# Two-layer stack: recurrence, attention, chunked state, FFN, gated per-layer input

A Trainium2 kernel in raw Bass, and a series of changes to it. Each change is traced through the code, then its result is given.

The kernel keeps 1056 tokens feature-major in `x` as eight 128-row tiles and works through them in three token tiles of 352 columns. The sync engine streams weight blocks into the two slots of `raw`, and GpSimd splits each block into a `float32r` high part in `wh` and a remainder in `wl`. TensorE forms every dense product from three matmuls over the high and low parts of weights and activations, accumulating in the eight PSUM banks. The scalar engine applies activation functions and writes the high copies such as `xh` and `hh`, while the vector engine multiplies into the two slots of `tmpb`, writes the low parts such as `xl` and `hl`, and adds results to `x`. Counting semaphores that only rise order all of this, also between instructions of one engine.

## The inputs

The reference program's inputs, by name, type and shape:

~~~text
x_prompt: float32 [1, 1024, 1024]
x_sample: float32 [1, 32, 1024]
cache_a_conv: float32 [1, 1, 3, 512]
state_a_h: float32 [1, 1, 512]
cache_b_k: float32 [1, 1, 128, 2, 64]
cache_b_v: float32 [1, 1, 128, 2, 64]
cache_c_conv: float32 [1, 1, 3, 1024]
state_c_C: float32 [1, 1, 4, 256, 256]
state_c_n: float32 [1, 1, 4, 256]
state_c_m: float32 [1, 1, 4]
p_prompt: float32 [2, 1, 1024, 256]
p_sample: float32 [2, 1, 32, 256]
norm_mix_g: float32 [2, 1024]
norm_ffn_g: float32 [2, 1024]
final_g: float32 [1024]
ab_w_in: float32 [1, 1024, 1792]
ab_conv_w: float32 [1, 4, 512]
ab_conv_b: float32 [1, 512]
ab_w_r: float32 [1, 8, 64, 64]
ab_b_r: float32 [1, 512]
ab_w_i: float32 [1, 8, 64, 64]
ab_b_i: float32 [1, 512]
ab_lambda: float32 [1, 512]
ab_sinks: float32 [1, 8]
ab_w_out: float32 [1, 1024, 1024]
c_w_in: float32 [1, 1024, 3080]
c_b_gate: float32 [1, 8]
c_conv_w: float32 [1, 4, 1024]
c_conv_b: float32 [1, 1024]
c_w_q: float32 [1, 256, 4, 4]
c_w_k: float32 [1, 256, 4, 4]
c_norm_g: float32 [1, 1024]
c_w_out: float32 [1, 1024, 1024]
ffn_w_in: float32 [2, 1024, 5632]
ffn_w_out: float32 [2, 2816, 1024]
ple_w_proj: float32 [2, 256, 1024]
ple_w_gate: float32 [2, 1024, 1024]
~~~

## The kernel

This version passes the check below. Parts that the changes do not touch are left out, as marked.

~~~python
from contextlib import ExitStack, contextmanager
import numpy as np
import concourse.bass as bass
from concourse import mybir
F32 = mybir.dt.float32
F32R = mybir.dt.float32r
ALU = mybir.AluOpType
ACT = mybir.ActivationFunctionType
AX = mybir.AxisListType
ds = bass.ds
P = 128
D = 1024
KT = D // P
TP, TS = 1024, 32
TOK = TP + TS
NT = 3
TW = TOK // NT
LAST = TP - 2 * TW
EPS = 1e-6
NEG = -1e30
AT = 4
UA = 3 + TP + 3 + TS
CA = UA - 3
SA = TP + 3
HD = 64
SLOTS = 11
NQ = 9
CH = 9
H = 4
HC = 256
UC = 3 + TP + 3 + P
CC = UC - 3
F_TILES = 22
FCH = F_TILES // 2
SLOPE = [2.0 ** -(h + 1) for h in range(8)]
# ... lines 36 to 47 left out
NBLK = B1_PLE + B_PLE
NW = 4
NRAW = 2
VEC = {}
# ... lines 52 to 57 left out
NVEC = (_at + 7) // 8 * 8
assert B1_VO % NW in (0, 2)
class Steps:
    def __init__(self, eng, sem):
        self.eng, self.sem, self.base, self.n = eng, sem, 0, 0
    def mark(self, ins):
        ins.then_inc(self.sem, 1)
        self.n += 1
    def wait(self):
        self.eng.wait_ge(self.sem, self.base + self.n)
    def __call__(self, ins):
        self.mark(ins)
        self.wait()
    @contextmanager
    def loop(self, first, end, marks):
        base, n = self.base, self.n
        with self.eng.Fori(first, end) as i:
            self.base, self.n = base + n + (i - first) * marks, 0
            yield i
            assert self.n == marks, (self.n, marks)
        self.base, self.n = base + n + (end - first) * marks, 0
def build(nc, I, O):
    with ExitStack() as ctx:
        base = (nc.sbuf_base + 31) // 32 * 32
        def at(name, off, shape, dt=F32):
            return nc.alloc_sbuf_tensor_at(name, shape, dt, offset=base + 4 * off, align_bytes=4)
        def sem(name):
            return ctx.enter_context(nc.semaphore(name))
# ... lines 86 to 88 left out
        XP = KT * TOK + 96
# ... lines 90 to 156 left out
        assert c + 13760 <= m + 14784
        iq = at("iq", m + 14784, [P, H, HC + 1])
        st = at("st", m + 15812, [P, 128])
        rsmall = at("rsmall", m + 15812 + 128, [4, 64])
        ps = ctx.enter_context(nc.psum_tensor("ps", [P, 8, 512], F32))
        def bank(b, n=TW):
            return ps[:, b, 0:n]
        xsave = nc.dram_tensor("xsave", [P, KT, TOK], F32, kind="Internal").ap()
        vod = nc.dram_tensor("vod", [CH, P, 2 * D], F32, kind="Internal").ap()
        raw_landed = [sem(f"raw_landed{i}") for i in range(NRAW)]
        raw_free = sem("raw_free")
        hi_made = sem("hi_made")
        zero_ready = sem("zero_ready")
        block_done = sem("block_done")
        acc_done = sem("acc_done")
        acc_free = sem("acc_free")
        init_done = sem("init_done")
        const_in = sem("const_in")
        m0_in = sem("m0_in")
        lam_abs = sem("lam_abs")
        lam_exp = sem("lam_exp")
        sp_ready = sem("sp_ready")
        aconv_sent = sem("aconv_sent")
        kv_sent = sem("kv_sent")
        ah_kept = sem("ah_kept")
# ... lines 182 to 272 left out
        def vec(name, j=0, n=1):
            return vecs[:, VEC[name] + j:VEC[name] + j + n]
# ... lines 275 to 284 left out
        XLN = {n: KT * NT * j for j, n in enumerate(("mix0", "ffn0", "ple0", "mix1", "ffn1", "ple1"))}
        DA = 24
        def hilo(pe, out, whi, wlo, mhi, mlo, first, last):
            pe.matmul(out, whi, mhi, start=first, stop=False)
            pe.matmul(out, whi, mlo, start=False, stop=False)
            return pe.matmul(out, wlo, mhi, start=False, stop=last)
        @block.sync
        def _(sp):
            with sp.Fori(0, NBLK // NRAW) as i:
                for j in range(NRAW):
                    sp.wait_ge(raw_free, NRAW * i + j + 1)
                    sp.dma_start(raw[:, j, :], I["wstream"][NRAW * i + j]).then_inc(raw_landed[j], 16)
        @block.gpsimd
        def _(pool):
            pool.memset(seeds[:, 0:1], 0.0).then_inc(raw_free, NRAW)
            pool.memset(seeds[:, 1:2], 0.0).then_inc(block_done, NW)
            pool.memset(seeds[:, 2:3], 0.0).then_inc(acc_free, 6)
            pool.memset(seeds[:, 3:4], 0.0).then_inc(down_added, DA)
            pool.memset(seeds[:, 4:5], 0.0).then_inc(silu_done, 2)
            pool.memset(seeds[:, 6:7], 0.0).then_inc(zero_ready, 1)
            zero = seeds[:, 6:7].to_broadcast([P, KT * P])
            pool.wait_ge(zero_ready, 1)
            with pool.Fori(0, NBLK // NW) as i:
                for j in range(NW):
                    r = j % NRAW
                    pool.wait_ge(raw_landed[r], 16 * (NW // NRAW) * i + 16 * (j // NRAW + 1))
                    pool.wait_ge(block_done, NW * i + j + 1)
                    hi = wh[:, j, :, :].rearrange("p k c -> p (k c)")
                    lo = wl[:, j, :, :].rearrange("p k c -> p (k c)")
                    pool.tensor_tensor(hi, raw[:, r, :], zero, ALU.add).then_inc(hi_made, 1)
                    pool.wait_ge(hi_made, NW * i + j + 1)
                    pool.tensor_tensor(lo, raw[:, r, :], hi.bitcast(F32), ALU.subtract).then_inc(raw_free, 1)
        def split_count(b):
            return b + 1 + NRAW
        def done_count(b):
            return b + 1 + NW
        @block.tensor
        def _(pe):
            def norm(ni):
                with pe.Fori(0, NT) as i:
                    pe.wait_ge(rt_ready, 3 * ni + i)
                    for k in range(KT):
                        pe.wait_ge(sq_ready, (3 * ni + i) * KT + k + 1)
                        mm = pe.matmul(bank(6), ones[:, :], tmpa[:, k % 2, :], start=(k == 0), stop=(k == KT - 1))
                        mm.then_inc(ss_done if k == KT - 1 else sq_used, 1)
            def dense(slot, b, free, bank0, xl_at=None):
                pe.wait_ge(raw_free, split_count(b))
                for tt in range(NT):
                    if xl_at is not None:
                        pe.wait_ge(xl_ready, xl_at + KT * (tt + 1))
                    pe.wait_ge(acc_free, free + tt + 1)
                    for k in range(KT):
                        mm = hilo(pe, bank(bank0 + tt), wh[:, slot, k, :], wl[:, slot, k, :],
                                  xh[:, k, tt * TW:(tt + 1) * TW], xl[:, k, tt * TW:(tt + 1) * TW],
                                  k == 0, k == KT - 1)
                    mm.then_inc(acc_done if tt < NT - 1 else block_done, 1)
            def dense_loop(phase, b0, nb, xl_at=None):
                with pe.Fori(0, nb // NW) as i:
                    for j in range(NW):
                        dense((b0 + j) % NW, b0 + NW * i + j, FREE0[phase] - 6 + (NW * i + j) * 3,
                              (OFF[phase] + 3 * j) % 6, xl_at)
            def lru_gates(t):
                pe.wait_ge(uc_ready, t + 1)
                for u in range(6):
                    w, tt = u // 3, u % 3
                    n = 6 * t + u
                    if n >= 2:
                        pe.wait_ge(gate_out, n - 1)
                    pe.matmul(bank(6 + u % 2, 353), lbd[:, w, t, :], uc[:, tt * 353:(tt + 1) * 353],
                              start=True, stop=True).then_inc(gate_done, 1)
            def scores(n, kvh):
                pe.wait_ge(qk_staged, 2 * n + 2)
                if not (isinstance(n, int) and n == 0):
                    pe.wait_ge(s_read, 2 * n + kvh - 1)
                for g in range(4):
                    out = ps[:, 2 * kvh + g // 2, (g % 2) * 256:(g % 2) * 256 + 256]
                    mm = pe.matmul(out, qs[kvh * HD:(kvh + 1) * HD, g, :], ks[kvh * HD:(kvh + 1) * HD, :],
                                   start=True, stop=True)
                mm.then_inc(s_done, 1)
            def attend(n, vslot, nxt):
# ... lines 365 to 388 left out
                mm.then_inc(ot_done, 1)
            def ffn(layer, b0):
                xl_at = XLN[f"ffn{layer}"]
                c0 = FCH * layer
                def up(cx, b, slot0, first=False):
                    for f in range(2):
                        pe.wait_ge(raw_free, split_count(b + 2 * f + 1))
                        for tt in range(NT):
                            pair = 6 * cx + 3 * f + tt
                            if first:
                                pe.wait_ge(xl_ready, xl_at + KT * (tt + 1))
                            if not (first and f == 0):
                                pe.wait_ge(h32_ready, pair - 2)
                            if not first and f == 0:
                                pe.wait_ge(down_added, DA + 24 * (cx - 2) + 18 + 2 * tt)
                            for w in range(2):
                                slot = (slot0 + 2 * f + w) % NW
# ... lines 406 to 411 left out
                            else:
                                mm.then_inc(block_done, 2)
                def down(cx, b, slot0, par, pairs):
                    pe.wait_ge(hl_ready, 6 * (cx + 1))
                    for u in range(24):
                        mo, tt = u // 3, u % 3
                        if u % 12 == 0:
                            pe.wait_ge(raw_free, split_count(b + u // 12))
                        if u < 6:
                            pe.wait_ge(h32_ready, pairs + u // 2 + 1)
                        pe.wait_ge(down_added, DA + 24 * cx + u - 7)
                        slot = (slot0 + u // 12) % NW
                        for kk in range(2):
# ... lines 425 to 438 left out
                down(cx, b0 + B_FFN - 2, (b0 + B_FFN - 2) % NW, (FCH - 1) % 2, 6 * cx + 3)
            def ple(layer, b0):
                pe.wait_ge(pl_ready, 2 * (layer + 1))
                pe.wait_ge(raw_free, split_count(b0 + 1))
                pe.wait_ge(down_added, DA + 24 * FCH * (layer + 1))
                for tt in range(NT):
                    for mo in range(KT):
                        u = KT * tt + mo
                        pe.wait_ge(acc_free, FREE0[f"proj{layer}"] - 6 + u + 1)
                        slot = (b0 + mo // 4) % NW
                        for kk in range(2):
# ... lines 450 to 486 left out
            attend(NQ - 1, NQ, None)
            pe.wait_ge(yl_ready, AT)
            pe.wait_ge(ol_ready, NQ)
            dense_loop("out0", B0_OUT, KT)
# ... lines 491 to 580 left out
            dense_loop("out1", B1_OUT, KT)
            norm(3)
            ffn(1, B1_FFN)
            ple(1, B1_PLE)
            norm(4)
        @block.vector
        def _(dve):
            step = Steps(dve, dve_step)
            def norm(ni):
                with dve.Fori(0, NT) as i:
                    g = 3 * ni + i
                    dve.wait_ge(rt_ready, g + 1)
                    dve.wait_ge(xt_ready, KT * g)
                    dve.reciprocal(rstd[:, :], rt[:, :]).then_inc(rstd_ready, 1)
                    dve.wait_ge(rstd_ready, g + 1)
                    gname = ("g_mix0", "g_ffn0", "g_mix1", "g_ffn1")[ni]
                    base_h = XLN[("mix0", "ffn0", "mix1", "ffn1")[ni]]
                    def low(k):
                        dve.wait_ge(xh_ready, base_h + KT * i + k + 1)
                        dve.tensor_tensor(xl[:, k, ds(i * TW, TW)], tmpb[:, k % 2, :],
                                          xh[:, k, ds(i * TW, TW)].bitcast(F32), ALU.subtract).then_inc(xl_ready, 1)
                    for k in range(KT):
                        dve.wait_ge(xl_ready, base_h + KT * i + max(k - 1, 0))
                        dve.scalar_tensor_tensor(tmpb[:, k % 2, :], x[:, k, ds(i * TW, TW)], vec(gname, k),
                                                 rstd[:, :], ALU.mult, ALU.mult).then_inc(xt_ready, 1)
                        if k >= 1:
                            low(k - 1)
                    low(KT - 1)
            def unit_wait(tt, done, b):
                if tt < NT - 1:
                    dve.wait_ge(acc_done, done)
                else:
                    dve.wait_ge(block_done, done_count(b))
            def add_loop(phase, b0):
                with dve.Fori(0, KT // NW) as i:
                    for j in range(NW):
                        for tt in range(NT):
                            n = NW * i + j
                            unit_wait(tt, DONE0[phase] + 2 * n + tt + 1, b0 + n)
                            xs = x[:, ds(n, 1), tt * TW:(tt + 1) * TW].rearrange("p a t -> p (a t)")
                            dve.tensor_tensor(xs, bank((OFF[phase] + 3 * j + tt) % 6), xs, ALU.add).then_inc(acc_free, 1)
            def ffn(layer):
                c0 = FCH * layer
                def hidden(cx, par):
                    def low(v):
                        f, tt = v // 3, v % 3
                        dve.wait_ge(hh_ready, 6 * cx + v + 1)
                        dve.tensor_tensor(hl[:, par, f, tt * TW:(tt + 1) * TW], tmpb[:, v % 2, :],
                                          hh[:, par, f, tt * TW:(tt + 1) * TW].bitcast(F32),
                                          ALU.subtract).then_inc(hl_ready, 1)
                    for v in range(6):
                        dve.wait_ge(sil_ready, 6 * cx + v + 1)
                        if not (isinstance(cx, int) and v < 2):
                            dve.wait_ge(hl_ready, 6 * cx + v - 1)
                        dve.tensor_tensor(tmpb[:, v % 2, :], bank(2 * (v % 3) + 1), tmpa[:, v % 2, :],
                                          ALU.mult).then_inc(h32_ready, 1)
                        if v >= 1:
                            low(v - 1)
                    low(5)
                def add(cx, b):
                    for u in range(24):
                        mo, tt = u // 3, u % 3
                        if u % 12 == 11:
                            dve.wait_ge(block_done, done_count(b + u // 12))
                        else:
                            dve.wait_ge(down_done, 22 * cx + u + 1 - u // 12)
                        dve.wait_ge(down_added, DA + 24 * (cx - 1) + u + 1)
                        xs = x[:, mo, tt * TW:(tt + 1) * TW]
                        dve.tensor_tensor(xs, bank(u % 8), xs, ALU.add).then_inc(down_added, 1)
                b0 = (B0_FFN, B1_FFN)[layer]
                dve.wait_ge(xl_ready, XLN[f"ffn{layer}"] + KT * NT)
                hidden(c0, 0)
                with dve.Fori(0, FCH // 2) as i:
                    for j in range(2):
                        hidden(c0 + 1 + 2 * i + j, (j + 1) % 2)
                        add(c0 + 2 * i + j, b0 + 4 + 12 * i + 6 * j + 4)
                add(c0 + FCH - 1, b0 + B_FFN - 2)
            def ple(layer, b0):
                base_h = XLN[f"ple{layer}"]
                for kk in range(2):
                    dve.wait_ge(ph_ready, 2 * layer + kk + 1)
                    dve.tensor_tensor(pl[:, kk, :], praw[:, kk, :], ph[:, kk, :].bitcast(F32),
                                      ALU.subtract).then_inc(pl_ready, 1)
                for tt in range(NT):
                    for k in range(KT):
                        dve.wait_ge(xh_ready, base_h + KT * tt + k + 1)
                        sl = slice(tt * TW, (tt + 1) * TW)
                        dve.tensor_tensor(xl[:, k, sl], x[:, k, sl], xh[:, k, sl].bitcast(F32),
                                          ALU.subtract).then_inc(xl_ready, 1)
                free = FREE0[f"gate{layer}"]
                dve.wait_ge(acc_free, free)
                with dve.Fori(0, KT // NW) as i:
                    for j in range(NW):
                        for tt in range(NT):
                            n = NW * i + j
                            u = 3 * j + tt
                            dve.wait_ge(sg_ready, 24 * layer + 3 * n + tt + 1)
                            dve.wait_ge(ple_added, 24 * layer + 3 * n + tt)
                            sl = slice(tt * TW, (tt + 1) * TW)
                            pv = pp[:, ds(n, 1), sl].rearrange("p a t -> p (a t)")
                            xs = x[:, ds(n, 1), sl].rearrange("p a t -> p (a t)")
                            dve.tensor_tensor(tmpb[:, u % 2, :], tmpa[:, u % 2, :], pv, ALU.mult).then_inc(acc_free, 1)
                            dve.wait_ge(acc_free, free + 3 * n + tt + 1)
                            dve.tensor_tensor(xs, tmpb[:, u % 2, :], xs, ALU.add).then_inc(ple_added, 1)
            def log1p(z, e, q, p):
                step(dve.tensor_scalar(z, e, 2.0, None, ALU.add))
                step(dve.reciprocal(z, z))
                step(dve.tensor_tensor(z, z, e, ALU.mult))
                step(dve.tensor_tensor(q, z, z, ALU.mult))
                step(dve.tensor_scalar(p, q, 1.0 / 19.0, None, ALU.mult))
                for d in range(17, 1, -2):
                    step(dve.scalar_tensor_tensor(p, p, 1.0 / d, q, ALU.add, ALU.mult))
                step(dve.scalar_tensor_tensor(p, p, 1.0, z, ALU.add, ALU.mult))
            dve.memset(xh_flat[:, KT * TOK:XP].bitcast(F32), 0.0).then_inc(init_done, 1)
            dve.memset(xl_flat[:, KT * TOK:XP].bitcast(F32), 0.0).then_inc(init_done, 1)
            for t in range(AT):
                dve.memset(ua[:, t, 0:3], 0.0).then_inc(init_done, 1)
            dve.memset(kt[:, 0:P], 0.0).then_inc(init_done, 1)
            dve.memset(kt[:, 10 * P + TS:11 * P], 0.0).then_inc(init_done, 1)
            dve.memset(vtok[:, 0, :], 0.0).then_inc(init_done, 1)
            dve.memset(vtok[:, 10, :], 0.0).then_inc(init_done, 1)
            dve.wait_ge(const_in, 48)
            lam, (e_, z_, q_, p_, sp8, sp4, ab, mx) = vec("lam", 0, 4), [asmall[:, j, :] for j in range(8)]
            dve.scalar_tensor_tensor(ab, lam, -1.0, lam, ALU.mult, ALU.max).then_inc(lam_abs, 1)
            dve.wait_ge(lam_exp, 1)
            log1p(z_, e_, q_, p_)
            step(dve.tensor_scalar(mx, lam, -1.0, 0.0, ALU.mult, ALU.max))
            step(dve.scalar_tensor_tensor(mx, p_, 2.0, mx, ALU.mult, ALU.add))
            dve.tensor_scalar(sp4, mx, 4.0, None, ALU.mult).then_inc(sp_ready, 1)
            dve.tensor_scalar(sp8, mx, -8.0, None, ALU.mult).then_inc(sp_ready, 1)
            norm(0)
            dve.wait_ge(acc_free, FREE0["in0"] + 3 * 8)
            dve.wait_ge(v_ready, 3)
            dve.wait_ge(kv_sent, 48)
            dve.wait_ge(m0_in, 16 * 5)
            dve.wait_ge(init_done, 2 + AT + 4)
            for t in range(AT):
                if t > 0:
                    dve.wait_ge(sq4_ready, t)
                step(dve.tensor_scalar(uc[:, :], ua[:, t, 0:CA], vec("a_w", t), vec("a_b", t), ALU.mult, ALU.add))
                for j in range(1, 4):
                    ins = dve.scalar_tensor_tensor(uc[:, :], ua[:, t, j:j + CA], vec("a_w", 4 * j + t), uc[:, :],
                                                   ALU.mult, ALU.add)
                    if j < 3:
                        step(ins)
                    else:
                        ins.then_inc(uc_ready, 1)
                dve.wait_ge(uc_ready, t + 1)
                dve.wait_ge(gate_out, 6 * t + 6)
# ... lines 730 to 744 left out
            dve.wait_ge(acc_free, FREE0["in0"] + 42)
            dve.wait_ge(h_ready, AT)
            def y_low(t):
                dve.wait_ge(yh_ready, t + 1)
                yb = (lr1, lr2)[t % 2]
                dve.tensor_tensor(xl[:, t, :], yb[:, 0:TOK], xh[:, t, :].bitcast(F32),
                                  ALU.subtract).then_inc(yl_ready, 1)
# ... lines 752 to 761 left out
            dve.wait_ge(ah_kept, 2)
            dve.wait_ge(yl_ready, AT)
            def before(n, kvh, var):
                dve.wait_ge(s_done, 2 * n + kvh + 1)
                if not (isinstance(n, int) and n == 0):
                    dve.wait_ge(pt_done, 2 * n + kvh - 1)
                for g in range(4):
# ... lines 769 to 773 left out
                    else:
                        ins.then_inc(s_read, 1)
                step.wait()
                dve.wait_ge(s_read, 2 * n + kvh + 1)
# ... lines 778 to 793 left out
            def out_low(n, col, width):
                dve.wait_ge(oh_ready, n + 1)
                ov = ps[:, 7, :].rearrange("p (g t) -> p g t", g=4)[:, :, 0:width]
                dve.tensor_tensor(xl[:, 4:8, ds(col, width)], ov, xh[:, 4:8, ds(col, width)].bitcast(F32),
                                  ALU.subtract).then_inc(ol_ready, 1)
            def attend(n, nxt, var, col, width):
                for kvh in range(2):
                    after(n, kvh)
                    if nxt is not None:
                        before(nxt, kvh, var)
                out_low(n, col, width)
# ... lines 805 to 817 left out
            dve.wait_ge(x_saved, 16)
            dve.wait_ge(xl_ready, XLN["mix1"] + KT * NT)
            dve.memset(uu[:, :, 0:3], 0.0).then_inc(pads_ready, 1)
            dve.memset(uu[:, :, 6 + TOK:UC], 0.0).then_inc(pads_ready, 1)
            R = [rows[:, j, :] for j in range(6)]
# ... lines 823 to 831 left out
            dve.wait_ge(acc_free, FREE0["g1"] + 3)
            dve.scalar_tensor_tensor(R[2], R[1], -1.0, R[1], ALU.mult, ALU.max).then_inc(fabs_ready, 1)
            dve.wait_ge(fexp_ready, 1)
            log1p(R[3], R[2], R[4], R[5])
# ... lines 836 to 850 left out
            def bc(v):
                return v.rearrange("p (c o) -> p c o", o=1).to_broadcast([4, CH, P])
            def by_chunk(v):
                return v.rearrange("p (c t) -> p c t", c=CH)
# ... lines 855 to 862 left out
            with step.loop(0, KT // 2, 2 * 3) as i:
                for j in range(2):
# ... lines 865 to 867 left out
                    def uv(o):
                        return uu[:, ds(n, 1), o:o + CC].rearrange("p a t -> p (a t)")
                    def cvec(name, o):
                        return vecs[:, ds(VEC[name] + o + n, 1)]
                    step(dve.tensor_scalar(cv, uv(0), cvec("c_w", 0), cvec("c_b", 0), ALU.mult, ALU.add))
                    for o in range(1, 4):
# ... lines 874 to 876 left out
                        else:
                            ins.then_inc(ct_ready, 1)
            dve.wait_ge(silu_done, KT + 2)
            dve.memset(cs[:, :, :, :].rearrange("p h k e -> p (h k e)"), 0.0).then_inc(c_zero, 1)
            dve.memset(vb[:, :, HC:HC + 1], 1.0).then_inc(c_zero, 1)
            dve.wait_ge(c_zero, 2)
            def chunk(n, col, width):
# ... lines 884 to 902 left out
                step(dve.tensor_tensor(st[:, 32:36], st[:, 32:36],
                                       cols[:, ds(n, 1), 2, :].rearrange("p a h -> p (a h)"), ALU.max))
                step(dve.reciprocal(st[:, 36:40], st[:, 32:36]))
                dve.wait_ge(o_in, 16 * (n + 1))
                dve.wait_ge(htr_done, n)
                for h in range(H):
                    step.mark(dve.scalar_tensor_tensor(hb[:, h, :], iq[:, h, 0:HC], st[:, 36 + h:37 + h],
                                                       ob[:, h, :], ALU.mult, ALU.mult))
                step.wait()
                for h in range(H):
                    step.mark(dve.bn_stats(st[:, 6 * h:6 * h + 6], hb[:, h, :]))
                step.wait()
                for u in range(8):
                    if u == 2:
                        for h in range(H):
                            dve.bn_aggr(st[:, 24 + 2 * h:26 + 2 * h], st[:, 6 * h:6 * h + 6]).then_inc(var_ready, 1)
                    dve.wait_ge(cup_done, 8 * n + u + 1)
                    csv = cs[:, u // 2, u % 2, :]
                    dve.scalar_tensor_tensor(csv, csv, decay_col(n, u // 2), bank(4 + u % 2, HC + 1),
                                             ALU.mult, ALU.add).then_inc(cup_read, 1)
                dve.wait_ge(sd_ready, n + 1)
                step(dve.reciprocal(st[:, 44:48], st[:, 40:44]))
                for h in range(H):
                    dve.tensor_scalar(hb[:, h, :], hb[:, h, :], st[:, 24 + 2 * h:25 + 2 * h], st[:, 44 + h:45 + h],
                                      ALU.subtract, ALU.mult).then_inc(hb_ready, 1)
                dve.wait_ge(ch_ready, n + 1)
                for t in range(KT):
                    ins = dve.scalar_tensor_tensor(xl[:, t, ds(col, width)],
# ... lines 931 to 934 left out
                    else:
                        ins.then_inc(cl_ready, 1)
            def wcol(q, n, h):
                return cols[:, ds(n, 1), q, h:h + 1].rearrange("p a h -> p (a h)")
            def decay_col(n, h):
                return decay[:, ds(n, 1), h:h + 1].rearrange("p a h -> p (a h)")
# ... lines 941 to 948 left out
            ple(1, B1_PLE)
            dve.wait_ge(ple_added, 48)
            with dve.Fori(0, NT) as i:
                dve.wait_ge(rt_ready, 12 + i + 1)
                dve.wait_ge(xt_ready, KT * (12 + i))
                dve.reciprocal(rstd[:, :], rt[:, :]).then_inc(rstd_ready, 1)
                dve.wait_ge(rstd_ready, 12 + i + 1)
                for k in range(KT):
                    dve.scalar_tensor_tensor(ybuf[:, k, ds(i * TW, TW)], x[:, k, ds(i * TW, TW)], vec("g_fin", k),
                                             rstd[:, :], ALU.mult, ALU.mult).then_inc(xt_ready, 1)
        @block.scalar
        def _(act):
            def norm(ni):
                with act.Fori(0, NT) as i:
# ... lines 963 to 973 left out
                    if ni < 4:
                        base_h = XLN[("mix0", "ffn0", "mix1", "ffn1")[ni]]
                        for k in range(KT):
                            act.wait_ge(xt_ready, KT * g + k + 1)
                            act.activation(xh[:, k, ds(i * TW, TW)], tmpb[:, k % 2, :], ACT.Copy).then_inc(xh_ready, 1)
            def ffn(layer):
                c0 = FCH * layer
                def hidden(cx, b, par, outs):
                    if outs:
                        act.wait_ge(down_added, DA + 24 * (cx - 1))
                    def high(v):
                        f, tt = v // 3, v % 3
                        act.wait_ge(h32_ready, 6 * cx + v + 1)
                        act.activation(hh[:, par, f, tt * TW:(tt + 1) * TW], tmpb[:, v % 2, :],
                                       ACT.Copy).then_inc(hh_ready, 1)
                    for v in range(6):
                        f, tt = v // 3, v % 3
                        if tt < 2:
                            act.wait_ge(pair_done, 4 * cx + 2 * f + tt + 1)
                        else:
                            act.wait_ge(block_done, done_count(b + 2 * f + 1))
                        act.activation(tmpa[:, v % 2, :], bank(2 * tt), ACT.Silu).then_inc(sil_ready, 1)
                        if v >= 1:
                            high(v - 1)
                    high(5)
                b0 = (B0_FFN, B1_FFN)[layer]
                hidden(c0, b0, 0, False)
                with act.Fori(0, FCH // 2) as i:
                    for j in range(2):
                        hidden(c0 + 1 + 2 * i + j, b0 + 4 + 12 * i + 6 * j, (j + 1) % 2, True)
            def ple(layer, b0):
                act.wait_ge(p_in, 16 * (layer + 1))
                for kk in range(2):
                    act.activation(ph[:, kk, :], praw[:, kk, :], ACT.Copy).then_inc(ph_ready, 1)
                act.wait_ge(down_added, DA + 24 * FCH * (layer + 1))
                off = OFF[f"proj{layer}"]
                for tt in range(NT):
# ... lines 1011 to 1013 left out
                    for mo in range(KT):
                        u = KT * tt + mo
                        if u < 23:
                            act.wait_ge(acc_done, DONE0[f"proj{layer}"] + u + 1)
                        else:
                            act.wait_ge(block_done, done_count(b0 + 1))
                        act.activation(pp[:, mo, sl], bank((u + off) % 6), ACT.Copy).then_inc(acc_free, 1)
                with act.Fori(0, KT // NW) as i:
                    for j in range(NW):
                        for tt in range(NT):
                            n = NW * i + j
                            u = 3 * j + tt
                            unit_wait(tt, DONE0[f"gate{layer}"] + 2 * n + tt + 1, b0 + 2 + n)
                            act.wait_ge(acc_free, FREE0[f"gate{layer}"] + 3 * n + tt - 1)
                            act.activation(tmpa[:, u % 2, :], bank((OFF[f"gate{layer}"] + u) % 6),
                                           ACT.Sigmoid).then_inc(sg_ready, 1)
            def unit_wait(tt, done, b):
                if tt < NT - 1:
                    act.wait_ge(acc_done, done)
                else:
                    act.wait_ge(block_done, done_count(b))
# ... lines 1035 to 1047 left out
            def copy_out(j):
                for tt in range(NT):
                    unit_wait(tt, DONE0["in0"] + 2 * j + tt + 1, B0_IN + j)
                    src = bank((OFF["in0"] + 3 * j + tt) % 6)
                    if j < 5:
                        dst, sample = (ua[:, j, :], 6 + TP) if j < 4 else (kt[:, :], 10 * P)
                        off = 3 if j < 4 else P
                        if tt < NT - 1:
                            act.activation(dst[:, off + tt * TW:off + (tt + 1) * TW], src, ACT.Copy).then_inc(acc_free, 1)
                        else:
                            act.activation(dst[:, off + tt * TW:off + TP], src[:, 0:LAST], ACT.Copy)
                            act.activation(dst[:, sample:sample + TS], src[:, LAST:TW], ACT.Copy).then_inc(acc_free, 1)
                        continue
                    sl = slice(tt * TW, (tt + 1) * TW)
                    if j == 5:
                        act.activation(vt[:, sl], src, ACT.Copy).then_inc(acc_free, 1)
                    elif j < 10:
                        act.activation(qt0[:, j - 6, sl], src, ACT.Copy).then_inc(acc_free, 1)
                    else:
                        act.activation(ga[:, j - 10, sl], src, ACT.Gelu_apprx_tanh).then_inc(acc_free, 1)
            def lru(t):
                act.wait_ge(h_ready, t)
                for u in range(6):
                    act.wait_ge(gate_done, 6 * t + u + 1)
                    dst, b = ((lr1, "b_r"), (lr3, "b_i"))[u // 3]
                    sl = slice((u % 3) * 353, (u % 3 + 1) * 353)
                    act.activation(dst[:, sl], bank(6 + u % 2, 353), ACT.Sigmoid, bias=vec(b, t)).then_inc(gate_out, 1)
                act.wait_ge(gate_out, 6 * t + 6)
                act.activation(lr2[:, :], lr1[:, :], ACT.Exp, scale=asmall[:, 4, t:t + 1]).then_inc(et_ready, 1)
                act.activation(lr1[:, :], lr1[:, :], ACT.Tanh, scale=asmall[:, 5, t:t + 1]).then_inc(et_ready, 1)
                act.wait_ge(et_ready, 2 * t + 2)
                act.wait_ge(iu_done, t + 1)
                act.activation(uc[:, :], lr1[:, :], ACT.Sqrt, scale=4.0).then_inc(sq4_ready, 1)
            act.wait_ge(m0_in, 16 * 5)
            act.wait_ge(init_done, 2 + AT + 4)
            for j in range(8):
                copy_out(j)
                if j == 4:
                    act.wait_ge(acc_free, FREE0["in0"] + 15)
                    act.dma_start(O["a_conv_o"][:, :, 0:3], ua[:, :, TP:TP + 3]).then_inc(aconv_sent, 16)
                    act.dma_start(O["a_conv_o"][:, :, 3:6], ua[:, :, UA - 3:UA]).then_inc(aconv_sent, 16)
                    act.dma_start(O["k_o"][:, 0:P], kt[:, TP:TP + P]).then_inc(kv_sent, 16)
                    act.dma_start(O["k_o"][:, P:P + TS], kt[:, 10 * P:10 * P + TS]).then_inc(kv_sent, 16)
                if j == 6:
                    act.wait_ge(acc_free, FREE0["in0"] + 18)
                    act.dma_start(O["v_o"], vt[:, TOK - P - TS:TOK]).then_inc(kv_sent, 16)
            for j in range(3):
# ... lines 1095 to 1101 left out
            for j in range(8, 14):
                copy_out(j)
                if 8 <= j < 12:
                    lru(j - 8)
            act.wait_ge(h_ready, AT)
            act.activation(asmall[:, 2, :], ua[:, :, TP - 1], ACT.Copy).then_inc(ah_kept, 1)
            act.activation(asmall[:, 3, :], ua[:, :, CA - 1], ACT.Copy).then_inc(ah_kept, 1)
# ... lines 1109 to 1111 left out
            for t in range(AT):
                act.wait_ge(y_ready, t + 1)
                act.activation(xh[:, t, :], (lr1, lr2)[t % 2][:, 0:TOK], ACT.Copy).then_inc(yh_ready, 1)
            act.wait_ge(yl_ready, AT)
            act.dma_start(x[:, 0:4, :], I["xT"][:, 0:4, :]).then_inc(x_in, 16)
            def stage_qk(n, col, width, kcol):
                act.wait_ge(s_done, 2 * n)
                act.activation(qs[:, :, 0:width], qt0[:, :, ds(col, width)], ACT.Copy).then_inc(qk_staged, 1)
                act.activation(ks[:, :], kt[:, ds(kcol, 2 * P)], ACT.Copy).then_inc(qk_staged, 1)
            def exps(n, kvh):
                act.wait_ge(nm_ready, 2 * n + kvh + 1)
                act.activation(sm[:, kvh, 3, :], sm[:, kvh, 2, :], ACT.Exp)
                for g in range(4):
                    ins = act.activation(ss[:, kvh, g, :], ss[:, kvh, g, :], ACT.Exp, bias=sm[:, kvh, 1, g:g + 1],
                                         scale=0.125, accum_out=sm[:, kvh, 4, g:g + 1])
                ins.then_inc(exp_done, 1)
            def attend(n, nxt, ncol, nwidth, nkcol, col, width):
                if nxt is not None:
# ... lines 1130 to 1156 left out
            ple(0, B0_PLE)
            act.wait_ge(ple_added, 24)
            act.dma_start(xsave, x[:, :, :]).then_inc(x_saved, 16)
            act.dma_start(cbd[:, :, :, :], I["cbd"]).then_inc(c_in, 16)
# ... lines 1161 to 1163 left out
            act.wait_ge(x_saved, 16)
            act.wait_ge(xl_ready, XLN["mix1"] + KT * NT)
            act.dma_start(uu[:, :, 3 + TP:6 + TP], I["c_conv"]).then_inc(c_in, 16)
            act.wait_ge(c_in, 64)
# ... lines 1168 to 1178 left out
            def row_exps():
                act.wait_ge(rows_log, 1)
                act.activation(rsmall[:, 60:62], rows[:, 3, TP - 1:TOK:TS], ACT.Copy).then_inc(m_kept, 1)
                act.wait_ge(m_kept, 1)
                act.dma_start(O["m_o"], rsmall[:, 60:62]).then_inc(m_sent, 16)
                act.activation(rows[:, 4, :], rows[:, 3, :], ACT.Exp, scale=-1.0)
                act.activation(rows[:, 5, :], rows[:, 5, :], ACT.Exp)
                act.activation(rows[:, 1, :], rows[:, 1, :], ACT.Exp)
                act.activation(rsmall[:, 32:41], rsmall[:, 32:41], ACT.Exp).then_inc(rows_ready, 1)
# ... lines 1188 to 1192 left out
            act.wait_ge(acc_free, FREE0["u1"] + 24)
            act.activation(seeds[:, 5:6], seeds[:, 0:1], ACT.Copy).then_inc(block_done, 1)
            act.dma_start(O["c_conv_o"][:, :, 0:3], uu[:, :, TP:TP + 3]).then_inc(cconv_sent, 16)
            act.dma_start(O["c_conv_o"][:, :, 3:6], uu[:, :, 3 + TOK:6 + TOK]).then_inc(cconv_sent, 16)
# ... lines 1197 to 1202 left out
            def silu(n, j):
                act.wait_ge(ct_ready, n + 1)
                act.activation(uu[:, ds(n, 1), 0:CC].rearrange("p a t -> p (a t)"), ct[j][:, :],
                               ACT.Silu).then_inc(silu_done, 1)
# ... lines 1207 to 1223 left out
            def load_v(n):
                act.dma_start(vb[:, :, 0:HC], vod[n, :, 0:D].rearrange("p (h e) -> p h e", h=H)
                              if isinstance(n, int) else
                              vod[ds(n, 1), :, 0:D].rearrange("a p (h e) -> (a p) h e", h=H)).then_inc(v_in, 16)
            def load_o(n):
                act.dma_start(ob[:, :, :], vod[n, :, D:2 * D].rearrange("p (h e) -> p h e", h=H)
                              if isinstance(n, int) else
                              vod[ds(n, 1), :, D:2 * D].rearrange("a p (h e) -> (a p) h e", h=H)).then_inc(o_in, 16)
            def chunk(n, col, width, more):
# ... lines 1233 to 1238 left out
                for h in range(H):
                    ins = act.activation(dw[:, h, :], dw[:, h, :], ACT.Exp,
                                         bias=cols[:, ds(n, 1), 0, h:h + 1].rearrange("p a h -> p (a h)"))
                ins.then_inc(dw_ready, 1)
                act.wait_ge(hb_ready, 4 * n)
                for h in range(H):
                    act.wait_ge(num_done, 4 * n + h + 1)
                    act.activation(iq[:, h, :], bank((3, 7)[h % 2], HC + 1), ACT.Copy,
                                   scale=cols[:, ds(n, 1), 1, h:h + 1].rearrange("p a h -> p (a h)")).then_inc(iq_ready, 1)
                act.wait_ge(var_ready, 4 * n + 4)
                act.activation(st[:, 40:44], st[:, 25:32:2], ACT.Sqrt, bias=vec("eps")).then_inc(sd_ready, 1)
                if more:
                    act.wait_ge(cup_read, 8 * n + 8)
# ... lines 1252 to 1255 left out
                for t in range(KT):
                    ins = act.activation(xh[:, t, ds(col, width)], ps[:, t // 4, (t % 4) * P:(t % 4) * P + width],
                                         ACT.Copy, scale=vec("c_g", t))
                ins.then_inc(ch_ready, 1)
            for j in range(2):
                act.wait_ge(stage_out[j], 16 * CH * 4)
# ... lines 1262 to 1292 left out
def tiles(v):
    return v.reshape(-1, P).T
def blocks(w):
    n = w.shape[1] // P
    return w.reshape(KT, P, n, P).transpose(2, 1, 0, 3).reshape(n, P, KT * P)
def pairs(w):
    return w.reshape(2, P, 2, 4, P).transpose(2, 1, 3, 0, 4).reshape(2, P, KT * P)
def block_diagonal(w):
    n, b, _ = w.shape
    per = P // b
    out = np.zeros((P, n // per, P), w.dtype)
    for i in range(n):
        t, r = i // per, (i % per) * b
        out[r:r + b, t, r:r + b] = w[i]
    return out
_OUT = {"yT": (P, KT, TOK), "a_conv_o": (P, AT, 6), "a_h_o": (P, 2, AT), "k_o": (P, P + TS), "v_o": (P, P + TS),
        "c_conv_o": (P, KT, 6), "c_o": (2, P, H, 2, HC + 1), "m_o": (H, 2)}
def kernel(x_prompt, x_sample, cache_a_conv, state_a_h, cache_b_k, cache_b_v, cache_c_conv, state_c_C, state_c_n,
# ... lines 1311 to 1317 left out
    def feature_major(prompt, sample):
        v = np.concatenate([prompt[0], sample[0]], axis=0)
        return v.T.reshape(-1, P, TOK).transpose(1, 0, 2)
# ... lines 1321 to 1331 left out
    def ffn(j):
        wi, wd = np.asarray(ffn_w_in[j]), np.asarray(ffn_w_out[j])
        gate, up = blocks(wi[:, :F_TILES * P]), blocks(wi[:, F_TILES * P:])
        ups = [np.stack([b for t in (2 * c, 2 * c + 1) for b in (gate[t], up[t])]) for c in range(FCH)]
        downs = [pairs(wd[256 * c:256 * (c + 1)]) for c in range(FCH)]
        out = [ups[0]]
        for c in range(FCH - 1):
            out += [ups[c + 1], downs[c]]
        return out + [downs[-1]]
    def ple(j):
        return [pairs(np.asarray(ple_w_proj[j])), blocks(np.asarray(ple_w_gate[j]))]
# ... lines 1343 to 1348 left out
    def put(name, v):
        v = np.asarray(v)
        vecs[:, VEC[name]:VEC[name] + v.shape[1]] = v
# ... lines 1352 to 1393 left out
    ins = {n: nc.dram_tensor(n, v.shape, F32, kind="ExternalInput").ap() for n, v in a.items()}
    outs = {n: nc.dram_tensor(n, s, F32, kind="ExternalOutput").ap() for n, s in _OUT.items()}
# ... lines 1396 to 1412 left out
~~~

## The check

Each version is built for the chip and then run in the instruction-level simulator with its race detector on. The run must end, and the outputs must be finite and agree with the reference within bounds. A version can fail by a data race (a PSUM bank conflict among them), a semaphore race, a deadlock, NaN or inf, wrong values, a read of memory that it has not written, or a refusal by the build. The simulator fills memory that was never written with NaN and refuses most reads of bytes that still belong to an earlier tile.

## Change 1, to the kernel above

~~~diff
--- before.py
+++ after.py
@@ -166,7 +166,6 @@
         raw_landed = [sem(f"raw_landed{i}") for i in range(NRAW)]
         raw_free = sem("raw_free")
         hi_made = sem("hi_made")
-        zero_ready = sem("zero_ready")
         block_done = sem("block_done")
         acc_done = sem("acc_done")
         acc_free = sem("acc_free")
@@ -301,9 +300,6 @@
             pool.memset(seeds[:, 2:3], 0.0).then_inc(acc_free, 6)
             pool.memset(seeds[:, 3:4], 0.0).then_inc(down_added, DA)
             pool.memset(seeds[:, 4:5], 0.0).then_inc(silu_done, 2)
-            pool.memset(seeds[:, 6:7], 0.0).then_inc(zero_ready, 1)
-            zero = seeds[:, 6:7].to_broadcast([P, KT * P])
-            pool.wait_ge(zero_ready, 1)
             with pool.Fori(0, NBLK // NW) as i:
                 for j in range(NW):
                     r = j % NRAW
@@ -311,7 +307,7 @@
                     pool.wait_ge(block_done, NW * i + j + 1)
                     hi = wh[:, j, :, :].rearrange("p k c -> p (k c)")
                     lo = wl[:, j, :, :].rearrange("p k c -> p (k c)")
-                    pool.tensor_tensor(hi, raw[:, r, :], zero, ALU.add).then_inc(hi_made, 1)
+                    pool.tensor_copy(hi, raw[:, r, :]).then_inc(hi_made, 1)
                     pool.wait_ge(hi_made, NW * i + j + 1)
                     pool.tensor_tensor(lo, raw[:, r, :], hi.bitcast(F32), ALU.subtract).then_inc(raw_free, 1)
         def split_count(b):
@@ -675,7 +671,6 @@
                             n = NW * i + j
                             u = 3 * j + tt
                             dve.wait_ge(sg_ready, 24 * layer + 3 * n + tt + 1)
-                            dve.wait_ge(ple_added, 24 * layer + 3 * n + tt)
                             sl = slice(tt * TW, (tt + 1) * TW)
                             pv = pp[:, ds(n, 1), sl].rearrange("p a t -> p (a t)")
                             xs = x[:, ds(n, 1), sl].rearrange("p a t -> p (a t)")
@@ -912,10 +907,10 @@
                 for h in range(H):
                     step.mark(dve.bn_stats(st[:, 6 * h:6 * h + 6], hb[:, h, :]))
                 step.wait()
+                for h in range(H):
+                    ins = dve.bn_aggr(st[:, 24 + 2 * h:26 + 2 * h], st[:, 6 * h:6 * h + 6])
+                    ins.then_inc(var_ready, 1)
                 for u in range(8):
-                    if u == 2:
-                        for h in range(H):
-                            dve.bn_aggr(st[:, 24 + 2 * h:26 + 2 * h], st[:, 6 * h:6 * h + 6]).then_inc(var_ready, 1)
                     dve.wait_ge(cup_done, 8 * n + u + 1)
                     csv = cs[:, u // 2, u % 2, :]
                     dve.scalar_tensor_tensor(csv, csv, decay_col(n, u // 2), bank(4 + u % 2, HC + 1),
~~~

The change has GpSimd make `hi` with `tensor_copy` instead of adding `zero`, drops `zero_ready`, removes the `ple_added` wait before the product in `ple`, and moves `bn_aggr` ahead of the `cup_done` loop. Two things are to be checked: whether `hi` still holds the `float32r` value that `lo` is computed against, and whether each earlier add has read `tmpb[:, u % 2, :]` before the product overwrites it.

The new copy has the output of the former add, `hi`, and its input, `raw[:, r, :]`. Adding 0.0 to an element gives an equal value, so the same value meets the same output dtype. GpSimd then passes `pool.wait_ge(hi_made, NW * i + j + 1)` and subtracts `hi.bitcast(F32)`, the bits as stored. `lo` is the remainder against whatever the write kept, so the split holds.

Let U = 3 * n + tt. Product U writes slot U % 2, and the last reader of that slot is add U - 2. The vector queue holds add U - 2, product U - 1, a wait, add U - 1, product U. That wait, `dve.wait_ge(acc_free, free + 3 * n + tt + 1)`, is for free + U there, which needs product U - 1 complete. The Trainium skill's PSUM page calls the VectorE queue strict FIFO, so this completion covers add U - 2, queued ahead of it. For U = 0 and 1 the loop has no earlier add on the slot.

`bn_aggr` still follows the `step.wait()` that completes `bn_stats`, and still raises `var_ready` by four. In the printed lines the cells it writes were last read in the chunk before: by the Sqrt that `dve.wait_ge(sd_ready, n + 1)` awaited there, and by the `tensor_scalar` writes of `hb`, queued ahead of the `bn_stats` just completed.

Verdict: it passes the check.

Result: the version passed the check.

## Change 2, on top of change 1

~~~diff
--- before.py
+++ after.py
@@ -644,7 +644,6 @@
                         xs = x[:, mo, tt * TW:(tt + 1) * TW]
                         dve.tensor_tensor(xs, bank(u % 8), xs, ALU.add).then_inc(down_added, 1)
                 b0 = (B0_FFN, B1_FFN)[layer]
-                dve.wait_ge(xl_ready, XLN[f"ffn{layer}"] + KT * NT)
                 hidden(c0, 0)
                 with dve.Fori(0, FCH // 2) as i:
                     for j in range(2):
@@ -671,6 +670,7 @@
                             n = NW * i + j
                             u = 3 * j + tt
                             dve.wait_ge(sg_ready, 24 * layer + 3 * n + tt + 1)
+                            dve.wait_ge(ple_added, 24 * layer + 3 * n + tt)
                             sl = slice(tt * TW, (tt + 1) * TW)
                             pv = pp[:, ds(n, 1), sl].rearrange("p a t -> p (a t)")
                             xs = x[:, ds(n, 1), sl].rearrange("p a t -> p (a t)")
~~~

The change removes the vector engine's `xl_ready` wait ahead of `hidden(c0, 0)` in `ffn` and restores the `ple_added` wait in `ple`. Two things are to be checked: whether the last `low` subtractions of `norm` have read both slots of `tmpb` before `hidden` overwrites them, and whether every matmul in `up` reads `xl` only after its columns are written.

In layer 0 the `norm` that feeds `ffn` has base_h = XLN["ffn0"] = 24, so its last subtraction takes `xl_ready` to 48. In its last trip the vector queue ends with product 7, `low(6)`, `low(7)`. `low(6)` reads slot 0 of `tmpb` and `low(7)` slot 1. The wait inside `low(7)`, `xh_ready` at 48, reaches back through Copy 7 to product 7, which stands ahead of both reads.

`hidden(c0, 0)` then writes slot 0 at v = 0 after waiting for `sil_ready` at 1. That is the first Silu, which waits for `pair_done` at 1, the pair of token tile 0. The PE's `xl` wait for that tile is 24 + 8 = 32, far below the count of `low(6)`. So nothing orders the write of slot 0 behind the read by `low(6)`, and the first place breaks. Both stand on one queue; the rule broken is the detector's demand for a completion signal.

For the matmuls, the deleted line was on the vector queue. `up` has its own `pe.wait_ge(xl_ready, xl_at + KT * (tt + 1))`, at 32, 40 and 48.

Verdict: it fails with a data race.

Result: the version failed with a data race.

~~~text
RaceCondition: Single-core race (core 0)
WRITE(tmpb_63) without proper synchronization with prior op READ(tmpb_63) which is DVE instruction #425, but this WRITE is only synchronized with DVE instructions through #424.
Prior Instruction I-9239 : DVE TensorTensor out=[dt.float32r@xl_53_set:R[DVE_tmp_9242][[8544, 128], [1, 352]]] in=[dt.float32@tmpb_63_set:[[704, 128], [1, 352]], dt.float32@xh_52_set:R[DVE_tmp_9240][[8544, 128], [1, 352]]] op=AluOpType.subtract  update:S[xl_ready]++1
Current Instruction I-9255 : DVE TensorTensor wait:S[sil_ready]>=1 out=[dt.float32@tmpb_63_set:[[704, 128], [1, 352]]] in=[dt.float32@ps_set+512:[[4096, 128], [1, 352]], dt.float32@tmpa_62_set:[[704, 128], [1, 352]]] op=AluOpType.mult  update:S[h32_ready]++1
~~~

## Change 3, to the kernel above

~~~diff
--- before.py
+++ after.py
@@ -301,9 +301,6 @@
             pool.memset(seeds[:, 2:3], 0.0).then_inc(acc_free, 6)
             pool.memset(seeds[:, 3:4], 0.0).then_inc(down_added, DA)
             pool.memset(seeds[:, 4:5], 0.0).then_inc(silu_done, 2)
-            pool.memset(seeds[:, 6:7], 0.0).then_inc(zero_ready, 1)
-            zero = seeds[:, 6:7].to_broadcast([P, KT * P])
-            pool.wait_ge(zero_ready, 1)
             with pool.Fori(0, NBLK // NW) as i:
                 for j in range(NW):
                     r = j % NRAW
@@ -311,7 +308,7 @@
                     pool.wait_ge(block_done, NW * i + j + 1)
                     hi = wh[:, j, :, :].rearrange("p k c -> p (k c)")
                     lo = wl[:, j, :, :].rearrange("p k c -> p (k c)")
-                    pool.tensor_tensor(hi, raw[:, r, :], zero, ALU.add).then_inc(hi_made, 1)
+                    pool.tensor_copy(hi, raw[:, r, :]).then_inc(hi_made, 1)
                     pool.wait_ge(hi_made, NW * i + j + 1)
                     pool.tensor_tensor(lo, raw[:, r, :], hi.bitcast(F32), ALU.subtract).then_inc(raw_free, 1)
         def split_count(b):
~~~

The change makes `hi` on GpSimd with `tensor_copy` from `raw` instead of an add of `zero`, and removes the memset of `seeds[:, 6:7]` and the `zero_ready` wait. Two things are to be checked: whether no remaining instruction reads `seeds[:, 6:7]` or waits on `zero_ready`, and whether `tensor_copy` leaves in `hi` the `float32r` value that the matmuls and the subtraction into `lo` need.

The block under `@block.gpsimd` is printed whole. In it `zero` is a local name, built from `seeds[:, 6:7]` and used in the `hi` line alone, and that line now names only `hi` and `raw[:, r, :]`. The memset that raised `zero_ready` and the wait for it at 1 leave together, so GpSimd waits for no count that has lost its source. The other memsets of the block fill columns 0 to 4 and raise their own semaphores as they did. No other printed line reads column 6 of `seeds`, and `zero_ready` is named only where it is declared. The first place holds.

`raw[:, r, :]` has KT * P = 1024 fp32 elements per partition. An add of 0.0 and a copy pass equal values to the same `wh` slot, so the conversion on the write is the same. After `pool.wait_ge(hi_made, NW * i + j + 1)` the subtraction reads the stored `hi` through `bitcast(F32)`, and `lo` takes what `hi` left of `raw`. The subtraction raises `raw_free` to b + 1 + 2 for block b, the count `split_count(b)` that the PE awaits, so the matmuls find both parts finished. The second place holds.

Verdict: it passes the check.

Result: the version passed the check.

## Change 4, on top of change 1

~~~diff
--- before.py
+++ after.py
@@ -586,7 +586,6 @@
                 with dve.Fori(0, NT) as i:
                     g = 3 * ni + i
                     dve.wait_ge(rt_ready, g + 1)
-                    dve.wait_ge(xt_ready, KT * g)
                     dve.reciprocal(rstd[:, :], rt[:, :]).then_inc(rstd_ready, 1)
                     dve.wait_ge(rstd_ready, g + 1)
                     gname = ("g_mix0", "g_ffn0", "g_mix1", "g_ffn1")[ni]
@@ -671,6 +670,7 @@
                             n = NW * i + j
                             u = 3 * j + tt
                             dve.wait_ge(sg_ready, 24 * layer + 3 * n + tt + 1)
+                            dve.wait_ge(ple_added, 24 * layer + 3 * n + tt)
                             sl = slice(tt * TW, (tt + 1) * TW)
                             pv = pp[:, ds(n, 1), sl].rearrange("p a t -> p (a t)")
                             xs = x[:, ds(n, 1), sl].rearrange("p a t -> p (a t)")
~~~

The change removes the vector engine's `xt_ready` wait before the reciprocal into `rstd` in `norm`, and restores the `ple_added` wait in `ple`. Two things are to be checked: whether every product of the previous token tile has read `rstd` before the reciprocal overwrites it, and whether the restored `ple_added` threshold counts only adds issued before that wait.

The eight products of a token tile read `rstd` and raise `xt_ready` once each. After product 7 the vector engine issues `low(6)` and `low(7)`, and `low(7)` waits for `xh_ready` at base_h + KT * i + 8. The scalar engine's eighth Copy of the tile supplies that count, and it is issued only after `act.wait_ge(xt_ready, KT * g + k + 1)` at k = 7, that is 8 * g + 8. All eight products have then completed. The next reciprocal follows `low(7)` in the vector engine's program, both from one trip to the next and from one `norm` to the next, so `rstd` has no reader left when it is overwritten. The first place holds.

In `ple`, each unit issues one add that raises `ple_added`, and a layer has KT * NT = 24 units. Ahead of unit 3 * n + tt of a layer, 24 * layer + 3 * n + tt adds have been issued, exactly the restored threshold. At the first unit it is 0 in layer 0 and 24 in layer 1. The wait asks for no add behind itself, so it always passes.

Verdict: it passes the check.

Result: the version passed the check.
